# A change to a kernel

A Trainium2 kernel in raw Bass. Each change is traced through the code before it is run; then its result is given, and at the end why.

## The inputs

From the reference program:

~~~python
D_MODEL = 1024
BATCH = 1
SEQ = 1024
DEPTH = 1
DEC_BATCH = 8
DEC_SEQ = 8
PAST_LEN = 4096
PAGE_SIZE = 128
A_HEADS = 6
A_HEAD_DIM = 64
A_WIDTH = A_HEADS * A_HEAD_DIM
DECAY_LORA = 64
ICLR_LORA = 64
GATE_LORA = 128
A_COLS = 3 * A_WIDTH + DECAY_LORA + ICLR_LORA + GATE_LORA
B_HEADS = 6
B_NOPE_DIM = 64
B_ROPE_DIM = 32
B_V_DIM = 64
B_WIDTH = B_HEADS * B_V_DIM
KV_RANK = 256
ROPE_BASE = 10000.0
B_COLS = B_HEADS * (B_NOPE_DIM + B_ROPE_DIM) + KV_RANK + B_ROPE_DIM
Q_BLOCK = 128
C_GROUPS = 4
C_GROUP_DIM = 64
C_WIDTH = C_GROUPS * C_GROUP_DIM
POOL_WINDOWS = (2, 4, 8, 16)
POOL_PREFIX = 15
IN_COLS = A_COLS + B_COLS + C_WIDTH
D_FF = 2816
CONV_WIDTH = 3
NORM_EPS = 1e-6
GN_EPS = A_HEAD_DIM * 1e-5
kernel_name = 'hymba_rwkv7_mla_pool_convglu_step'
~~~

The reference program's inputs, by name, type and shape:

~~~text
x_prompt: float32 [1, 1024, 1024]
x_sample: float32 [8, 8, 1024]
cache_kv_latent: float32 [1, 320, 128, 256]
cache_k_rope: float32 [1, 320, 128, 32]
page_table: int32 [8, 32]
state_wkv: float32 [1, 8, 6, 64, 64]
state_shift: float32 [1, 8, 1408]
state_pool: float32 [1, 8, 15, 256]
state_conv: float32 [1, 8, 2, 2816]
norm_mix_g: float32 [1, 1024]
w_in: float32 [1, 1024, 2528]
mu_shift: float32 [1, 1408]
decay_w0: float32 [1, 384]
decay_w2: float32 [1, 64, 384]
iclr_a0: float32 [1, 384]
iclr_a2: float32 [1, 64, 384]
gate_g2: float32 [1, 128, 384]
k_k: float32 [1, 384]
k_a: float32 [1, 384]
r_k: float32 [1, 6, 64]
lnx_w: float32 [1, 384]
lnx_b: float32 [1, 384]
kv_norm_g: float32 [1, 256]
w_uk: float32 [1, 256, 6, 64]
w_uv: float32 [1, 256, 6, 64]
pool_w: float32 [1, 4, 64, 64]
pool_scale: float32 [1, 256]
w_out: float32 [1, 1024, 1024]
norm_ffn_g: float32 [1, 1024]
w_up: float32 [1, 1024, 5632]
conv_w: float32 [1, 3, 2816]
conv_b: float32 [1, 2816]
w_down: float32 [1, 2816, 1024]
norm_final_g: float32 [1024]
~~~

## The kernel

This version passes the check below. Parts that the changes do not touch are left out, as marked.

~~~python
from contextlib import ExitStack
import numpy as np
import concourse.bass as bass
from concourse import mybir
# ... lines 5 to 10 stand in the diff
P = 128
D = 1024
KD = D // P
SEQ = 1024
NB = 8
TS = 8
NS = NB * TS
T = SEQ + NS
TT = (T + P - 1) // P
TPAD = TT * P
NPAGE = 32
PAGE = 128
NPOOL = 320
H = 6
HD = 64
AW = H * HD
A_COLS = 3 * AW + 256
A_TILES = A_COLS // P
RANK = 256
ROPE = 32
# ... lines 31 to 36 left out
SCALE = float(HD + ROPE) ** -0.5
# ... lines 38 to 40 left out
NEG = -1e30
# ... lines 42 to 55 left out
def constants():
# ... lines 57 to 98 left out
    newmask = np.where(new, 0.0, NEG).astype(f).reshape(P, NB // 2 * NS)
    heads = np.zeros((P, 3, 32 + P), f)
    for m in range(3):
        for half in range(2):
            heads[HD * half:HD * half + HD, m, 2 * m + half] = 1.0
            heads[2 * m + half:96:32, m, 32 + HD * half:32 + HD * half + HD] = 1.0
    return {"c_heads": heads, "c_const": c, "c_rope": rope, "c_fresh": fresh, "c_newmask": newmask}
def build(nc, I, outs, upto="all"):
    (y_prompt, y_sample, kv_p, kr_p, wkv_p, shift_p, pool_p, conv_p, kv_s, kr_s, wkv_s, shift_s, pool_s,
     conv_s) = outs
    ctx = ExitStack()
    with ctx:
        def sb(name, words, dt=F32, parts=P):
            return ctx.enter_context(nc.sbuf_tensor(name, [parts, words], dt))
        stage_sems = []
        def sem(name):
            stage_sems.append(nc.alloc_semaphore(name))
            return stage_sems[-1]
# ... lines 117 to 122 left out
                               for n, k in (("w_in_in", 2), ("w_out_in", 2), ("w_ffn_in", 3)))
        def new_stage():
# ... lines 125 to 131 stand in the diff
        RC = RS + A_TILES * TPAD
        RW = RC + (NCONST + 7) // 8 * 8
        RM = RW + 4 * KD * P
        RK_ = RM + 1632
        WORK = 15296
        arena = sb("arena", RK_ + WORK)
        base = 16512
        def lay(name, word, words, dt=F32):
            assert word % 8 == 0 and word + words <= RK_ + WORK, (name, word, words)
# ... lines 141 to 145 left out
        wring = lay("weight_ring", RW, 4 * KD * P)
        small = lay("small", RM, 1632)
        work = lay("work", RK_, WORK)
# ... lines 149 to 163 left out
        ident, ones = C("ident"), C("ones")
        at = [0]
        def piece(n):
            at[0] += n
            assert at[0] <= 1632, at
            return small[:, at[0] - n:at[0]]
        vecs = piece(NVEC + 2)[:, 0:NVEC]
        shiftT = piece(A_TILES * NB).rearrange("p (m b) -> p m b", m=A_TILES)
        lnx = piece(6)
        poolT = piece(2 * 120).rearrange("p (m q) -> p m q", m=2)
# ... lines 174 to 182 stand in the diff
            return vecs[:, VEC[name][0] + k:VEC[name][0] + k + 1]
        def chain(eng, signal):
# ... lines 185 to 190 left out
        class Carve:
            def __init__(self, base=0):
                self.at = base
            def take(self, n):
                self.at += n
                assert self.at <= WORK, self.at
                return work[:, self.at - n:self.at]
# ... lines 198 to 200 left out
        w_in_raw = [tiled(work[:, WORK - (2 - i) * KD * P:][:, 0:KD * P]) for i in range(2)]
        c_hi = sem("norm_hi")
        STATES_AT = 4
        cw = Carve()
# ... lines 205 to 222 left out
        with nc.Block() as block:
# ... lines 224 to 249 left out
            def _(sp):
                for i in range(TT):
# ... lines 252 to 255 left out
                    src = I["x_prompt"][0, i * P:(i + 1) * P, :] if i < TT - 1 else \
                        I["x_sample"].rearrange("b t d -> (b t) d")
                    sp.dma_start(xin[i % XS][0:n, :], src).then_inc(s_x[i % XS], 16)
# ... lines 259 to 376 left out
        tiles += [([(A + m * P, P)], ("qn", m)) for m in range(3)]
        tiles += [([(A + 384, P)], ("rope", 0)), ([(A + 512, 64), (A + 832, 32)], ("rope", 1)),
                  ([(A + 576, P)], ("ckv", 0)), ([(A + 704, P)], ("ckv", 1))]
        cw = Carve()
        ckv = cw.take(2 * T).rearrange("p (k t) -> p k t", k=2)
        rp = cw.take(2 * T).rearrange("p (k t) -> p k t", k=2)
        qn = cw.take(3 * T).rearrange("p (k t) -> p k t", k=3)
# ... lines 384 to 415 left out
        with nc.Block() as block:
# ... lines 417 to 487 left out
            def _(dve):
                in_lo(dve, 0)
                in_lo(dve, 1)
                for m in range(A_TILES):
# ... lines 492 to 499 left out
                    dve.tensor_tensor(s_new, s_all[:, :, 0:TS], s_all[:, :, 1:], ALU.subtract).then_inc(diffed, 1)
# ... lines 501 to 505 left out
                    dve.scalar_tensor_tensor(out=s_new, in0=s_new, scalar=vec("mu_shift", m), in1=s_all[:, :, 1:],
                                             op0=ALU.mult, op1=ALU.add).then_inc(mixed, 1)
# ... lines 508 to 546 left out
        cw = Carve(mla_end)
        vnat = cw.take(8 * AW).rearrange("p (i c) -> p i c", i=8)
        at4 = [0]
        def free(n):
            at4[0] += n
            assert at4[0] <= 7936
# ... lines 553 to 562 left out
        cs = wring[:, 0:2 * T].rearrange("p (a t) -> p a t", a=2)
        rot_sin = wring[:, 2 * T:3 * T]
        w_uv = wring[:, 3 * T:3 * T + 768].rearrange("p (k c) -> p k c", k=2)
        spare = actA[:, 0:3 * T]
        w_uk = res[:, 7936:8704].rearrange("p (k c) -> p k c", k=2)
        s_cs, s_wk, c_sq, c_sum, c_rt, c_ri, c_n, r_mm, r_sin, r_cos, r_done = (
            sem("angles_in"), sem("w_latent_in"), sem("latent_squared"), sem("latent_summed"),
            sem("latent_root"), sem("latent_recip"), sem("latent_normed"), sem("rotated"), sem("sin_part"),
# ... lines 571 to 577 stand in the diff
            def _(sp):
                sp.dma_start(cs, I["c_rope"]).then_inc(s_cs, 16)
# ... lines 580 to 583 left out
                sp.dma_start(w_uk, I["w_uk"][0].rearrange("(k p) h d -> p k (h d)", p=P)).then_inc(s_wk, 16)
# ... lines 585 to 593 left out
                for i in range(0, TT - 1, 4):
                    sp.wait_ge(n_cp, i + 4)
                    rows = slice(i * P, (i + 4) * P)
                    for dst, cols in ((kv_p, slice(0, RANK)), (kr_p, slice(RANK, RANK + ROPE))):
                        sp.dma_start(dst[0, 0, rows, :].rearrange("(i p) c -> p i c", p=P),
                                     nat[:, i:i + 4, cols]).then_inc(s_nat, 16)
                sp.wait_ge(n_cp, TT)
                sp.dma_start(kv_s[0].rearrange("b t c -> (b t) c"), nat[0:NS, TT - 1, 0:RANK]).then_inc(s_nat, 16)
                sp.dma_start(kr_s[0].rearrange("b t c -> (b t) c"), nat[0:NS, TT - 1, RANK:]).then_inc(s_nat, 16)
                sp.wait_ge(s_po, 80)
            @block.scalar
            def _(act):
                nc.scalar.activation(sqc, ckv, ACT.Square).then_inc(c_sq, 1)
                for c, (t0, n) in enumerate(CH):
                    act.wait_ge(c_sum, c + 1)
                    nc.scalar.activation(rinv[:, t0:t0 + n], PS[c][:, 0:n], ACT.Sqrt, bias=epsc[:, 0:1],
                                         scale=1.0 / RANK).then_inc(c_rt, 1)
                act.wait_ge(po_t, 4)
                for q, n in enumerate((30, 120, 120, 99)):
                    dst = po_nat[0:n, q] if q < 3 else sh_nat[0:n, :]
                    nc.scalar.copy(dst, PS[6][0:n, q * P:q * P + P]).then_inc(po_cp, 1)
                for m in range(2):
                    for c, (t0, n) in enumerate(CH):
                        act.wait_ge(pool_mm, 3 * m + c + 1)
                        nc.scalar.activation(mixT[:, 6 + m, t0:t0 + n], PS[(3, 0)[m] + c][:, 0:n], ACT.Copy,
                                             scale=vec("pool_scale", m)).then_inc(pool_cp, 1)
                for i in range(8):
                    act.wait_ge(v_mm, i + 1)
                    nc.scalar.copy(vnat[:, i], PS[i % 2][:, 0:AW]).then_inc(v_cp, 1)
# ... lines 623 to 629 stand in the diff
                    m = P if a == 0 else 96
                    pool.wait_ge(r_mm, j + 1)
                    nc.gpsimd.tensor_tensor(rp[0:m, a, t0:t0 + n], rp[0:m, a, t0:t0 + n], cs[0:m, 0, t0:t0 + n],
                                            ALU.mult).then_inc(r_cos, 1)
                    pool.wait_ge(r_sin, j + 1)
# ... lines 635 to 643 stand in the diff
                for c, (t0, n) in enumerate(CH):
                    dve.wait_ge(c_rt, c + 1)
                    dve.reciprocal(rinv[:, t0:t0 + n], rinv[:, t0:t0 + n]).then_inc(c_ri, 1)
                    dve.wait_ge(c_ri, c + 1)
                    for k in range(2):
                        dve.scalar_tensor_tensor(out=ckv[:, k, t0:t0 + n], in0=ckv[:, k, t0:t0 + n],
                                                 scalar=vec("kv_norm_g", k), in1=rinv[:, t0:t0 + n],
                                                 op0=ALU.mult, op1=ALU.mult).then_inc(c_n, 1)
                for j, (a, c) in enumerate(rope_jobs):
                    t0, n = CH[c]
                    m = P if a == 0 else 96
                    dve.wait_ge(r_mm, j + 1)
                    if j >= 3:
# ... lines 657 to 670 stand in the diff
                for c, (t0, n) in enumerate(CH):
                    for k in range(2):
                        last = pe.matmul(PS[c][:, 0:n], ones, sqc[:, k, t0:t0 + n], start=(k == 0), stop=(k == 1))
                    last.then_inc(c_sum, 1)
                for q, src in enumerate((po_p, po_s[:, 0:120], po_s[:, 120:240], shift_out)):
                    if q == 3:
                        src = src.rearrange("p j m -> p (j m)")
                    n = src.shape[1]
                    pe.transpose(PS[6][0:n, q * P:q * P + P], src, ident).then_inc(po_t, 1)
# ... lines 680 to 703 left out
                def values(tiles):
                    for i in tiles:
                        pe.wait_ge(c_n, 2 * (i * P // CH[0][1]) + 2)
# ... lines 707 to 719 left out
                for i in range(TT):
                    n = rows_of(i)
                    pe.wait_ge(r_done, i * P // CH[0][1] + 1)
                    if i >= 2:
                        pe.wait_ge(n_cp, i - 1)
                    for k in range(2):
                        pe.transpose(PS[6 + i % 2][0:n, k * P:(k + 1) * P], ckv[:, k, i * P:i * P + n], ident)
                    pe.transpose(PS[6 + i % 2][0:n, 256:288], rp[64:96, 1, i * P:i * P + n],
                                 ident[64:96, 64:96]).then_inc(n_t, 1)
        if upto == "latent":
            return
        NX = NB // 2
        NG = NPAGE // 4
        NPT = NG + 1
        NL = 5
        EARLY = 2
        loads = [(x, g) for x in range(NX) for g in range(NG)]
        kslot = [res[:, i * 1024:(i + 1) * 1024] for i in range(6)]
        kslot += [wring[:, i * 1024:(i + 1) * 1024] for i in range(4)]
        krr = res[:, 6144:6144 + 2 * NL * P].rearrange("p (s c) -> p s c", s=2 * NL)
        pages = res[:, 7424:7680].bitcast(I32)
        newmask = res[:, 7680:7936].rearrange("p (x c) -> p x c", x=NX)
        kv_pages = I["cache_kv_latent"][0].rearrange("n (p r) c -> n p (r c)", r=4)
        kr_pages = I["cache_k_rope"][0].rearrange("n (p r) c -> n p (r c)", r=4)
        s_pg, s_nm = nc.alloc_semaphore("page_table_in"), nc.alloc_semaphore("tables_in")
        s_k = [[nc.alloc_semaphore(f"rows_in{f}{i}") for i in range(NL)] for f in range(2)]
        s_kx = [nc.alloc_semaphore(f"rope_rows_in{i}") for i in range(NL)]
        def step_of(j):
            return j // NG * NPT + j % NG
# ... lines 749 to 752 left out
        def load_rows(eng, j, f, pages_of=range(4)):
            slot = 2 * (j % NL) + f
# ... lines 755 to 767 left out
        cw = Carve(mla_end + 8 * AW)
# ... lines 769 to 808 left out
        def copy_weights(eng_copy, eng, u, f):
            q, b0 = units[u]
            n = min(4, pairs[q][1] + 1 - b0) * P
            eng.wait_ge(p_t[f], u + 1)
            if u >= 2:
                eng.wait_ge(o_mm, u - 1)
            eng_copy(probT[2 * (u % 2) + f][:, 0:n], PS[4 + f][:, 0:n]).then_inc(p_cp[f], 1)
# ... lines 816 to 824 left out
        with nc.Block() as block:
# ... lines 826 to 863 left out
                def take(use):
                    for kind, x in freed_by[use]:
                        if kind == "keys":
                            pe.wait_ge(keys_cp, 4 * (x + 1))
                        else:
                            pe.wait_ge(p_exp, x + 1)
# ... lines 870 to 941 left out
            def _(dve):
                def softmax_max(it):
                    (m, i), f = pairs[it // 2], it % 2
                    w = (i + 1) * P
                    bank = [PS[b] for b in banks_of["item", it]]
# ... lines 947 to 964 left out
                def recips(q):
                    two = slice(2 * q, 2 * q + 2)
                    dve.wait_ge(p_exp, 2 * q + 2)
                    src = stat_a[:, 2, two]
                    if pairs[q][1] >= 4:
                        dve.tensor_tensor(stat_a[:, 1, two], stat_a[:, 1, two], src, ALU.add).then_inc(p_sum, 1)
                        dve.wait_ge(p_sum, sum(1 for _, i in pairs[:q + 1] if i >= 4))
                        src = stat_a[:, 1, two]
                    dve.reciprocal(stat_a[:, 3, two], src).then_inc(p_rec, 2)
# ... lines 974 to 998 left out
            def _(act):
                def copy_keys(m):
                    for half, b in enumerate(banks_of["keys", m]):
                        act.wait_ge(keys_mm, 2 * m + half + 1)
                        for f in range(2):
                            rows = slice(HD * f, HD * f + HD)
                            nc.scalar.copy(kcat[2 * (m % 2) + f][rows, 512 * half:512 * half + 512],
                                           PS[b][rows, :]).then_inc(keys_cp, 1)
                def weights(it):
# ... lines 1008 to 1012 left out
                    for j, b in enumerate(banks_of["item", it]):
                        n = min(512, w - 512 * j)
                        ins = nc.scalar.activation(prob[it % 3][:, 512 * j:512 * j + n], PS[b][:, 0:n], ACT.Exp,
                                                   bias=stat_a[:, 0, it:it + 1], scale=SCALE,
                                                   accum_out=stat_a[:, 2 - j, it:it + 1])
                    ins.then_inc(p_exp, 1)
                copy_keys(0)
                weights(0)
                weights(1)
                for q in range(NQ):
                    if q + 1 < NQ:
                        if keys_before(q + 1) is not None:
                            copy_keys(keys_before(q + 1))
                        weights(2 * q + 2)
                    for n, u in enumerate(units_of[q]):
                        copy_weights(nc.scalar.copy, act, u, 1)
                        if n == 0 and q + 1 < NQ:
                            weights(2 * q + 3)
        if upto == "attn":
# ... lines 1032 to 1115 stand in the diff
        j_max, j_w, j_sum, j_acc, j_t, j_cp, j_ready = (sem("join_max"), sem("join_weights"), sem("join_sum"),
# ... lines 1117 to 1122 stand in the diff
                    if j >= NL:
                        eng.wait_ge(do_mm, step_of(j - NL) + 1)
# ... lines 1125 to 1129 left out
            @block.gpsimd
            def _(pool):
# ... lines 1132 to 1177 stand in the diff
                    if s >= 1:
# ... lines 1179 to 1278 stand in the diff
                    dve.wait_ge(j_max, 2 * x + 1)
                    dve.tensor_scalar(tot[:, x, 1:2], tot[:, x, 0:1], -SCALE, None, ALU.mult).then_inc(j_max, 1)
                def join_sum(x):
                    dve.wait_ge(j_w, x + 1)
                    dve.wait_ge(dp_exp, NPT * (x + 1))
                    dve.tensor_tensor(sums[:, x, :], sums[:, x, :], wts[:, x, :], ALU.mult).then_inc(j_sum, 1)
                    dve.wait_ge(j_sum, 3 * x + 1)
                    dve.tensor_reduce(tot[:, x, 2:3], sums[:, x, :], AX_X, ALU.add).then_inc(j_sum, 1)
                    dve.wait_ge(j_sum, 3 * x + 2)
                    dve.reciprocal(tot[:, x, 3:4], tot[:, x, 2:3]).then_inc(j_sum, 1)
                def join(x, parts):
# ... lines 1290 to 1292 left out
                    dve.wait_ge(do_cp, NPT * x + parts[-1] + 1)
                    for g in parts:
                        w = wts[:, x, g:g + 1]
                        if g == 0:
                            dve.tensor_scalar(o, part[:, x % 2, g, :], w, None, ALU.mult).then_inc(j_acc, 1)
                        else:
                            dve.wait_ge(j_acc, NPT * x + g)
                            dve.scalar_tensor_tensor(out=o, in0=part[:, x % 2, g, :], scalar=w, in1=o,
                                                     op0=ALU.mult, op1=ALU.add).then_inc(j_acc, 1)
                    if parts[-1] < NPT - 1:
                        return
# ... lines 1304 to 1321 stand in the diff
                        join_sum(x - 1)
                    if 2 <= g < JOINED and x >= 1:
                        join(x - 1, range(2 * (g - 2), min(2 * (g - 1), NPT)))
# ... lines 1325 to 1331 stand in the diff
                    r = HD * (h % 2)
                    dve.tensor_copy(mixT[r:r + HD, 3 + h // 2, SEQ:T],
# ... lines 1334 to 1354 stand in the diff
                                         scale=SCALE).then_inc(j_w, 1)
# ... lines 1356 to 1377 stand in the diff
            return
        new_stage()
        cw = Carve()
        AR = cw.take(3 * TT * 2 * P).rearrange("p (m i w t) -> p m i w t", m=3, i=TT, w=2)
        loop_base = cw.at
        fresh, lg, cum, dec, icl, kkn, k2 = (cw.take(TPAD) for _ in range(7))
        w2 = wring[:, 0:AW]
        g2 = wring[:, AW:2 * AW]
        prod, di = wring[:, 768:768 + TPAD], wring[:, 768 + TPAD:768 + 2 * TPAD]
        nch = SEQ // CHUNK
        dc = piece(3 * (nch + NB)).rearrange("p (m c) -> p m c", m=3)
# ... lines 1389 to 1396 left out
        heads_in = wring[:, 768 + 2 * TPAD:768 + 2 * TPAD + 480].rearrange("p (m c) -> p m c", m=3)
        norms = wring[:, 768 + 2 * TPAD + 480:768 + 2 * TPAD + 864]
# ... lines 1399 to 1403 left out
        with nc.Block() as block:
# ... lines 1405 to 1412 left out
            def _(act):
                for m in range(3):
                    nc.scalar.activation(sq_tmp[m], sT[:, 3 + m], ACT.Square, scale=vec("k_k", m)).then_inc(p_kk, 1)
# ... lines 1416 to 1419 left out
                for m in range(3):
# ... lines 1421 to 1423 left out
                    for w, dst in enumerate((lg, icl)):
                        for c, (t0, n) in enumerate(tch):
                            act.wait_ge(z_mm, 6 * m + 3 * w + c + 1)
                            nc.scalar.activation(dst[:, t0:t0 + n], PS[3 * w + c][:, 0:n], ACT.Tanh, scale=0.5,
                                                 bias=halves[:, 3 * w + m:3 * w + m + 1]).then_inc(p_tw, 1)
                        if w == 0:
                            act.wait_ge(p_tw, 6 * m + 3)
                            nc.scalar.activation(lg, lg, ACT.Identity, bias=ones[:, 0:1]).then_inc(p_t1, 1)
                    act.wait_ge(p_tw, 6 * m + 6)
                    nc.scalar.activation(k2, icl, ACT.Identity, scale=halves[:, 6 + m:7 + m],
                                         bias=halves[:, 9 + m:10 + m]).then_inc(p_k2, 1)
                    act.wait_ge(p_dve, 2 * m + 1)
                    nc.scalar.activation(dec, cum, ACT.Exp, scale=DECAY / 2).then_inc(p_ex, 1)
                    nc.scalar.activation(di, cum, ACT.Exp, scale=-DECAY / 2).then_inc(p_ex, 1)
                    act.wait_ge(p_dve, 2 * m + 2)
                    nc.scalar.activation(lg, lg, ACT.Exp, scale=DECAY / 2).then_inc(p_ex, 1)
# ... lines 1440 to 1449 left out
            def _(pe):
                pe.wait_ge(s_hd, 16)
                for m in range(3):
                    pe.wait_ge(p_kk, m + 1)
                    for c, (t0, n) in enumerate(tch):
                        last = pe.matmul(PS[7][32 * c:32 * c + 32, 0:n], heads_in[:, m, 0:32],
                                         sq_tmp[m][:, t0:t0 + n], start=(m == 0), stop=(m == 2),
                                         skip_group_check=True)
# ... lines 1458 to 1552 left out
        cw = Carve(loop_base)
# ... lines 1554 to 2006 left out
        cw = Carve(loop_base)
# ... lines 2008 to 2130 left out
        cw = Carve(KD * T)
# ... lines 2132 to 2275 left out
        cw = Carve(2 * G * T)
# ... lines 2277 to 2543 left out
~~~

## The check

Each version is built for the chip and then run in the instruction-level simulator with its race detector on. The run must end, and the outputs must be finite and agree with the reference within bounds. A version can fail by a data race, a semaphore race, a deadlock, NaN or inf, wrong values, a read of memory that it has not written, or a refusal by the build. The simulator fills memory that was never written with NaN and refuses most reads of bytes that still belong to an earlier tile.

## Change 1, to the kernel above

~~~diff
--- before.py
+++ after.py
@@ -5,6 +5,7 @@
 ALU = mybir.AluOpType
 ACT = mybir.ActivationFunctionType
 AX_X = mybir.AxisListType.X
+AX_XY = mybir.AxisListType.XY
 F32 = mybir.dt.float32
 F32R = mybir.dt.float32r
 I32 = mybir.dt.int32
@@ -125,7 +126,8 @@
             nc.clear_and_free_semaphores(list(stage_sems))
             stage_sems.clear()
             nc.all_engine_barrier()
-        PS = [ctx.enter_context(nc.psum_tensor(f"bank{i}", [P, 512], F32)) for i in range(8)]
+        banks8 = ctx.enter_context(nc.psum_tensor("bank", [P, 8 * 512], F32))
+        PS = [banks8[:, 512 * i:512 * (i + 1)] for i in range(8)]
         R0 = 0
         RA = R0 + KD * T
         RS = RA + KD * T
@@ -174,9 +176,8 @@
         convT = piece(FT * 16).rearrange("p (m q) -> p m q", m=FT)
         stat = piece(32)
         epsc = piece(4)
-        ckv_new = piece(RANK)[0:NS, :]
-        ckvT_new = piece(2 * NS).rearrange("p (k t) -> p k t", k=2)
-        krT_new = piece(NS)
+        ckv_new = piece(RANK + ROPE)[0:NS, :]
+        new_t = piece(RANK + ROPE)[0:NS, :]
         halves = piece(12)
         shift_out = piece(9 * A_TILES).rearrange("p (j m) -> p j m", m=A_TILES)
         def vec(name, k):
@@ -571,7 +572,6 @@
             sem("cos_part"), sem("rope_done"))
         v_mm, v_cp, n_t, n_cp = (sem("values_ready"), sem("values_copied"), sem("rows_turned"),
                                  sem("rows_copied"))
-        s_kn = sem("new_keys_cleared")
         rope_jobs = [(a, c) for a in (1, 0) for c in range(3)]
         with nc.Block() as block:
             @block.sync
@@ -623,7 +623,6 @@
             @block.gpsimd
             def _(pool):
                 nc.gpsimd.memset(pool_w, 0.0).then_inc(s_pw0, 1)
-                nc.gpsimd.memset(krT_new, 0.0).then_inc(s_kn, 1)
                 pool.wait_ge(s_cs, 16)
                 for j, (a, c) in enumerate(rope_jobs):
                     t0, n = CH[c]
@@ -635,9 +634,6 @@
                     pool.wait_ge(r_cos, j + 1)
                     nc.gpsimd.tensor_tensor(rp[0:m, a, t0:t0 + n], rp[0:m, a, t0:t0 + n], rot_sin[0:m, t0:t0 + n],
                                             ALU.add).then_inc(r_done, 1)
-                pool.wait_ge(r_done, 6)
-                pool.wait_ge(s_kn, 1)
-                nc.gpsimd.tensor_copy(krT_new[64:96, :], rp[64:96, 1, SEQ:T])
             @block.vector
             def _(dve):
                 dve.wait_ge(s_cs, 16)
@@ -657,14 +653,12 @@
                         dve.wait_ge(r_done, j - 2)
                     dve.tensor_tensor(rot_sin[0:m, t0:t0 + n], PS[3 + j % 3][0:m, 0:n], cs[0:m, 1, t0:t0 + n],
                                       ALU.mult).then_inc(r_sin, 1)
-                dve.wait_ge(c_n, 6)
-                dve.tensor_copy(ckvT_new, ckv[:, :, SEQ:T])
                 for i in range(TT):
                     n = rows_of(i)
                     dve.wait_ge(n_t, i + 1)
                     dve.tensor_copy(nat[0:n, i, :], PS[6 + i % 2][0:n, 0:288]).then_inc(n_cp, 1)
                     if i == TT - 1:
-                        dve.tensor_copy(ckv_new, PS[6 + i % 2][0:n, 0:RANK]).then_inc(n_cp, 1)
+                        dve.tensor_copy(ckv_new, PS[6 + i % 2][0:n, 0:RANK + ROPE]).then_inc(n_cp, 1)
             @block.tensor
             def _(pe):
                 pe.wait_ge(c_sq, 1)
@@ -1032,84 +1026,87 @@
             return
         new_stage()
         QN = NX * P
-        cw = Carve(WORK - 6 * QN)
-        q_lat = cw.take(2 * QN).rearrange("p (k q) -> p k q", k=2)
-        q_rope = cw.take(4 * QN).rearrange("p (r q) -> p r q", r=4)
-        w_ukT = wring[:, 0:3 * RANK].rearrange("p (m c) -> p m c", m=3)
-        s_q0, s_qr, wu_t, wu_cp, ql_mm = (sem("queries_cleared"), sem("rope_q_set"), sem("w_uk_turned"),
-                                          sem("w_ukT_copied"), sem("q_lat_ready"))
+        KB = RANK // 32 + 1
+        cw = Carve(WORK - KB * QN)
+        q_blk = cw.take(KB * QN).rearrange("p (b x f c) -> p b x f c", b=KB, x=NX, f=2)
+        w_uk_b = wring[:, 0:3 * 4 * RANK].rearrange("p (m b q c) -> p m b q c", m=3, b=KB - 1, q=4)
+        o_t = spare[:, 0:2 * QN].rearrange("p (k q) -> p k q", k=2)
+        s_q0, wu_t, wu_cp, ql_mm, s_nt = (
+            sem("queries_cleared"), sem("w_uk_turned"), sem("w_uk_blocks_copied"), sem("q_lat_ready"),
+            sem("new_keys_turned"))
         def by_half(ap, h):
             return ap.rearrange("p (x f c) -> p f x c", x=NX, f=2)[:, :, :, h * TS:(h + 1) * TS]
         def of_sample(ap):
             return ap.rearrange("p (f x t) -> p f x t", f=2, x=NX)
         with nc.Block() as block:
+            def rope_queries(eng_copy, groups):
+                for h in range(H):
+                    r0 = ROPE * (h % 4)
+                    for g in groups:
+                        dst = q_blk[ROPE * g:ROPE * (g + 1), KB - 1, :, :, h * TS:(h + 1) * TS]
+                        eng_copy(dst.rearrange("p x f c -> p f x c"), of_sample(rp[r0:r0 + ROPE, h // 4, SEQ:T]))
+            def latent_queries(eng_copy, h):
+                src = PS[h].rearrange("p (b f x t) -> p b f x t", b=KB - 1, f=2, x=NX)
+                for f in range(2):
+                    eng_copy(q_blk[:, 0:KB - 1, :, f, h * TS:(h + 1) * TS], src[:, :, f])
+            def spread_w(eng_copy, m):
+                src = PS[7 - m][:, 0:RANK].rearrange("p (b c) -> p b c", b=KB - 1)
+                return eng_copy(w_uk_b[:, m], src.unsqueeze(2).broadcast_to([P, KB - 1, 4, 32]))
             @block.gpsimd
             def _(pool):
-                nc.gpsimd.memset(q_rope[:, 2:4], 0.0).then_inc(s_q0, 1)
-                nc.gpsimd.memset(q_lat, 0.0).then_inc(s_q0, 1)
+                nc.gpsimd.memset(q_blk[:, :, :, :, H * TS:HD], 0.0).then_inc(s_q0, 1)
+                pool.wait_ge(s_q0, 1)
+                rope_queries(nc.gpsimd.tensor_copy, (2, 3))
             @block.tensor
             def _(pe):
                 for m in range(3):
                     for k in range(2):
-                        last = pe.transpose(PS[m][:, k * P:(k + 1) * P], w_uk[:, k, m * P:(m + 1) * P], ident)
-                last.then_inc(wu_t, 1)
-                pe.wait_ge(wu_cp, 3)
-                for h in range(H):
-                    r = HD * (h % 2)
-                    for k in range(2):
-                        last = pe.matmul(PS[4 + k + 2 * (h % 2)][:, (h // 2) * NS:(h // 2 + 1) * NS],
-                                         w_ukT[r:r + HD, h // 2, k * P:(k + 1) * P],
-                                         qn[r:r + HD, h // 2, SEQ:T], start=True, stop=True)
-                last.then_inc(ql_mm, 1)
-            def rope_queries(eng_copy, versions):
-                for h in range(H):
-                    r0 = ROPE * (h % 4)
-                    for r in versions:
-                        eng_copy(by_half(q_rope[ROPE * r:ROPE * (r + 1), r], h),
-                                 of_sample(rp[r0:r0 + ROPE, h // 4, SEQ:T]))
-            def latent_queries(eng_copy, k):
-                for h in range(H):
-                    eng_copy(by_half(q_lat[:, k], h),
-                             of_sample(PS[4 + k + 2 * (h % 2)][:, (h // 2) * NS:(h // 2 + 1) * NS]))
+                        pe.transpose(PS[7 - m][:, k * P:(k + 1) * P],
+                                     w_uk[:, k, m * P:(m + 1) * P], ident).then_inc(wu_t, 1)
+                for m in range(3):
+                    pe.wait_ge(wu_cp, m + 1)
+                    for b in range(KB - 1):
+                        for f in range(2):
+                            r = slice(HD * f, HD * f + HD)
+                            last = pe.matmul(PS[2 * m + f][:, b * NS:(b + 1) * NS],
+                                             w_uk_b[r, m, b].rearrange("p q c -> p (q c)"), qn[r, m, SEQ:T],
+                                             start=True, stop=True)
+                    last.then_inc(ql_mm, 1)
             @block.vector
             def _(dve):
-                dve.memset(q_rope[:, 0:2], 0.0).then_inc(s_qr, 1)
-                dve.wait_ge(wu_t, 1)
                 for m in range(3):
-                    dve.tensor_copy(w_ukT[:, m], PS[m][:, 0:RANK]).then_inc(wu_cp, 1)
-                dve.wait_ge(s_qr, 1)
-                rope_queries(dve.tensor_copy, (0, 1))
-                dve.wait_ge(ql_mm, 1)
-                dve.wait_ge(s_q0, 2)
-                latent_queries(dve.tensor_copy, 0)
+                    dve.wait_ge(wu_t, 2 * m + 2)
+                    spread_w(dve.tensor_copy, m).then_inc(wu_cp, 1)
+                dve.transpose(new_t, ckv_new).then_inc(s_nt, 1)
+                for m in range(3):
+                    dve.wait_ge(ql_mm, m + 1)
+                    latent_queries(dve.tensor_copy, 2 * m)
             @block.scalar
             def _(act):
-                act.wait_ge(s_q0, 1)
-                rope_queries(nc.scalar.copy, (2, 3))
-                act.wait_ge(ql_mm, 1)
-                act.wait_ge(s_q0, 2)
-                latent_queries(nc.scalar.copy, 1)
+                rope_queries(nc.scalar.copy, (0, 1))
+                for m in range(3):
+                    act.wait_ge(ql_mm, m + 1)
+                    latent_queries(nc.scalar.copy, 2 * m + 1)
         if upto == "queries":
             return
         new_stage()
         cw = Carve()
-        keyT = cw.take(2 * 2 * 2 * 512).rearrange("p (s f k c) -> p s f k c", s=2, f=2, k=2)
-        krT = cw.take(2 * 2 * P).rearrange("p (s f c) -> p s f c", s=2, f=2)
-        pr = cw.take(2 * 512).rearrange("p (s c) -> p s c", s=2)
-        prT = cw.take(2 * 4 * P).rearrange("p (s c) -> p s c", s=2)
+        KT = 4 * RANK + P
+        key_t = cw.take(2 * 2 * KT).rearrange("p (s f c) -> p s f c", s=2, f=2)
+        pr = spare[:, 2 * QN:2 * QN + 2 * 512].rearrange("p (s c) -> p s c", s=2)
+        prT = spare[:, 2 * QN + 2 * 512:2 * QN + 4 * 512].rearrange("p (s c) -> p s c", s=2)
         part = cw.take(2 * NPT * RANK).rearrange("p (s g c) -> p s g c", s=2, g=NPT)
         o_nat = cw.take(2 * RANK).rearrange("p (s c) -> p s c", s=2)
         mx, bias, sums, wts = (cw.take(NX * NPT).rearrange("p (x g) -> p x g", x=NX) for _ in range(4))
         tot = cw.take(NX * 4).rearrange("p (x a) -> p x a", x=NX)
-        assert cw.at <= WORK - 6 * QN, cw.at
+        assert cw.at <= WORK - KB * QN, cw.at
         w_uv2 = res[:, 7936:8704].rearrange("p (k c) -> p k c", k=2)
         steps = [(x, g) for x in range(NX) for g in range(NPT)]
         NSTEP = len(steps)
         JOINED = 2 + (NPT + 1) // 2
         assert JOINED < NG
-        (k_t, k_cpa, k_cpb, ds_mm, ds_mask, ds_max, ds_bias, dp_exp, dp_t, dp_cp, do_mm, do_cp) = (
-            sem("rows_turned2"), sem("keysT_copied_a"),
-            sem("keysT_copied_b"), sem("dscores_ready"), sem("dscores_masked"), sem("dscores_max"),
+        (k_t, ds_mm, ds_mask, ds_max, ds_bias, dp_exp, dp_t, dp_cp, do_mm, do_cp) = (
+            sem("keys_turned"), sem("dscores_ready"), sem("dscores_masked"), sem("dscores_max"),
             sem("dscores_bias"), sem("dweights_ready"), sem("dweights_turned"), sem("dweightsT_copied"),
             sem("dparts_ready"), sem("dparts_copied"))
         s_uv = sem("w_uv_in")
@@ -1117,6 +1114,11 @@
                                                         sem("join_steps"), sem("joined_turned"),
                                                         sem("joined_copied"), sem("joined"))
         y_mm = sem("decode_values_ready")
+        def scores_of(s):
+            x, g = steps[s]
+            n, w = (4, P) if g < NG else (2, 32)
+            by_bank = banks8[:, 0:n * 512].rearrange("p (q w) -> p q w", q=n)
+            return by_bank[:, :, P * (s % 2):P * (s % 2) + w]
         with nc.Block() as block:
             def all_loads(eng, f):
                 for j in range(EARLY, len(loads)):
@@ -1132,46 +1134,28 @@
                 all_loads(pool, 1)
             @block.tensor
             def _(pe):
-                def turn_keys(j, f):
-                    slot = 2 * (j % NL) + f
-                    pe.wait_ge(s_k[f][j % NL], (128, 112)[f] * (j // NL + 1))
-                    if f == 1:
-                        pe.wait_ge(s_kx[j % NL], 16 * (j // NL + 1))
-                    n = 2 * j + f
-                    if n >= 1:
-                        pe.wait_ge(k_cpa, n)
-                        pe.wait_ge(k_cpb, 2 * n)
-                    rows = kslot[slot].rearrange("p (r c) -> p r c", r=4)
-                    for k in range(2):
-                        for r in range(4):
-                            pe.transpose(PS[k][:, r * P:(r + 1) * P], rows[:, r, k * P:(k + 1) * P], ident)
-                    pe.transpose(PS[2][:, 0:P], krr[:, slot, :], ident).then_inc(k_t, 1)
                 def dscores(s):
                     x, g = steps[s]
-                    bank = PS[3 + s % 2]
                     if s >= 2:
                         pe.wait_ge(dp_exp, s - 1)
-                    q = [(slice(HD * f, HD * f + HD), slice(x * P + HD * f, x * P + HD * f + HD)) for f in range(2)]
                     if g < NG:
                         j = x * NG + g
-                        pe.wait_ge(k_cpa, 2 * j + 2)
-                        pe.wait_ge(k_cpb, 4 * j + 4)
-                        for r in range(4):
-                            for f, (out, cols) in enumerate(q):
-                                pe.matmul(bank[out, r * P:(r + 1) * P], q_rope[:, r, cols], krT[:, j % 2, f, :],
-                                          start=(r == 0), stop=False, skip_group_check=True)
-                        for k in range(2):
-                            for f, (out, cols) in enumerate(q):
-                                last = pe.matmul(bank[out, :], q_lat[:, k, cols], keyT[:, j % 2, f, k, :],
-                                                 start=False, stop=(k == 1), skip_group_check=True)
-                    else:
-                        for k in range(2):
-                            for out, cols in q:
-                                pe.matmul(bank[out, 0:NS], q_lat[:, k, cols], ckvT_new[:, k], start=(k == 0),
-                                          stop=False, skip_group_check=True)
-                        for out, cols in q:
-                            last = pe.matmul(bank[out, 0:NS], q_rope[:, 2, cols], krT_new, start=False, stop=True,
-                                             skip_group_check=True)
+                        pe.wait_ge(k_t, 2 * j + 2)
+                    for b in range(KB):
+                        for q in range(4 if g < NG else 2):
+                            rows = slice(32 * q, 32 * q + 32)
+                            for f in range(2):
+                                out = PS[q][HD * f:HD * f + HD, P * (s % 2):P * (s % 2) + P]
+                                if g < NG and b < KB - 1:
+                                    keys = key_t[rows, j % 2, f, 0:4 * RANK].rearrange("p (r c) -> p r c", r=4)
+                                    keys = keys[:, :, 32 * b:32 * b + 32]
+                                    out = out.rearrange("p (r c) -> p r c", r=4)
+                                elif g < NG:
+                                    keys = key_t[rows, j % 2, f, 4 * RANK:KT]
+                                else:
+                                    keys, out = new_t[rows, 32 * b:32 * b + 32], out[:, 0:32]
+                                last = pe.matmul(out, q_blk[rows, b, x, f, :], keys, start=(b == 0),
+                                                 stop=(b == KB - 1), skip_group_check=True)
                     last.then_inc(ds_mm, 1)
                 def turn_weights(s):
                     pe.wait_ge(dp_exp, s + 1)
@@ -1179,100 +1163,80 @@
                         pe.wait_ge(dp_cp, s)
                     if steps[s][1] < NG:
                         for r in range(4):
-                            last = pe.transpose(PS[5][:, r * P:(r + 1) * P], pr[:, s % 2, r * P:(r + 1) * P], ident)
+                            last = pe.transpose(PS[4][:, r * P:(r + 1) * P], pr[:, s % 2, r * P:(r + 1) * P], ident)
                     else:
-                        last = pe.transpose(PS[5][0:NS, 0:P], pr[:, s % 2, 0:NS], ident)
+                        last = pe.transpose(PS[4][0:NS, 0:P], pr[:, s % 2, 0:NS], ident)
                     last.then_inc(dp_t, 1)
-                def dvalues(s, part_of):
+                def dvalues(s):
                     x, g = steps[s]
                     bank = PS[6 + s % 2]
-                    if part_of == 0:
-                        pe.wait_ge(dp_cp, s + 1)
-                        if s >= 2:
-                            pe.wait_ge(do_cp, s - 1)
+                    pe.wait_ge(dp_cp, s + 1)
+                    if s >= 2:
+                        pe.wait_ge(do_cp, s - 1)
                     if g < NG:
                         j = x * NG + g
-                        for r in (2 * part_of, 2 * part_of + 1):
+                        for r in range(4):
                             for f in range(2):
                                 rows = kslot[2 * (j % NL) + f]
                                 last = pe.matmul(bank[HD * f:HD * f + HD, 0:RANK],
                                                  prT[:, s % 2, r * P + HD * f:r * P + HD * f + HD],
                                                  rows[:, r * RANK:(r + 1) * RANK], start=(r == 0), stop=(r == 3),
                                                  skip_group_check=True)
-                    elif part_of == 1:
-                        last = pe.matmul(bank[:, 0:RANK], prT[0:NS, s % 2, 0:P], ckv_new, start=True, stop=True)
-                    if part_of == 1:
-                        last.then_inc(do_mm, 1)
+                    else:
+                        last = pe.matmul(bank[:, 0:RANK], prT[0:NS, s % 2, 0:P], ckv_new[:, 0:RANK], start=True,
+                                         stop=True)
+                    last.then_inc(do_mm, 1)
                 def turn_joined(x):
                     pe.wait_ge(j_ready, x + 1)
                     if x >= 1:
                         pe.wait_ge(j_cp, x)
                     for k in range(2):
-                        last = pe.transpose(PS[2][:, P + k * P:P + (k + 1) * P],
+                        last = pe.transpose(PS[5][:, k * P:(k + 1) * P],
                                             o_nat[:, x % 2, k * P:(k + 1) * P], ident)
                     last.then_inc(j_t, 1)
-                pe.wait_ge(s_nm, 16)
-                turn_keys(0, 0)
-                turn_keys(0, 1)
                 for s in range(NSTEP):
                     x, g = steps[s]
-                    following = s + 1 < NSTEP and steps[s + 1][1] < NG and steps[s + 1]
                     dscores(s)
                     if g == JOINED and x >= 1:
                         turn_joined(x - 1)
-                        pe.wait_ge(j_cp, x)
-                    if following:
-                        turn_keys(following[0] * NG + following[1], 0)
                     if s >= 1:
-                        dvalues(s - 1, 0)
-                    if following:
-                        turn_keys(following[0] * NG + following[1], 1)
+                        dvalues(s - 1)
                     turn_weights(s)
-                    if s >= 1:
-                        dvalues(s - 1, 1)
-                for half in range(2):
-                    dvalues(NSTEP - 1, half)
+                dvalues(NSTEP - 1)
                 turn_joined(NX - 1)
                 pe.wait_ge(j_cp, NX)
                 pe.wait_ge(s_uv, 16)
                 for h in range(H):
                     r = HD * (h % 2)
                     for k in range(2):
-                        rhs = by_half(q_lat[:, k], h)
+                        rhs = by_half(o_t[:, k], h)
                         last = pe.matmul(of_sample(PS[h % 2][r:r + HD, (h // 2) * NS:(h // 2 + 1) * NS]),
                                          w_uv2[:, k, h * HD:(h + 1) * HD], rhs, start=(k == 0), stop=(k == 1))
                 last.then_inc(y_mm, 1)
             @block.vector
             def _(dve):
-                def copy_keys(j, f):
-                    dve.wait_ge(k_t, 2 * j + f + 1)
+                def turn_keys(j):
                     if j >= 2:
                         dve.wait_ge(ds_mm, step_of(j - 2) + 1)
-                    dve.tensor_copy(keyT[:, j % 2, f, 0, :], PS[0][:, :]).then_inc(k_cpa, 1)
-                def copy_weights(s):
-                    dve.wait_ge(dp_t, s + 1)
-                    if s >= 2:
-                        dve.wait_ge(do_mm, s - 1)
-                    n, w = (P, 4 * P) if steps[s][1] < NG else (NS, P)
-                    dve.tensor_copy(prT[0:n, s % 2, 0:w], PS[5][0:n, 0:w]).then_inc(dp_cp, 1)
+                    for f in range(2):
+                        slot = 2 * (j % NL) + f
+                        dve.wait_ge(s_k[f][j % NL], (128, 112)[f] * (j // NL + 1))
+                        if f == 1:
+                            dve.wait_ge(s_kx[j % NL], 16 * (j // NL + 1))
+                        dve.transpose(key_t[:, j % 2, f, 0:4 * RANK], kslot[slot])
+                        dve.transpose(key_t[:, j % 2, f, 4 * RANK:KT], krr[:, slot, :]).then_inc(k_t, 1)
                 def softmax_max(s):
                     x, g = steps[s]
-                    w = 512 if g < NG else NS
-                    bank = PS[3 + s % 2]
                     dve.wait_ge(ds_mm, s + 1)
+                    src = scores_of(s)
                     if g == NG:
-                        dve.tensor_tensor(bank[:, 0:NS], bank[:, 0:NS], newmask[:, x], ALU.add).then_inc(ds_mask, 1)
+                        dve.tensor_tensor(src, src, newmask[:, x].rearrange("p (q c) -> p q c", q=2), ALU.add
+                                          ).then_inc(ds_mask, 1)
                         dve.wait_ge(ds_mask, x + 1)
-                    dve.tensor_reduce(mx[:, x, g:g + 1], bank[:, 0:w], AX_X, ALU.max).then_inc(ds_max, 1)
+                    dve.tensor_reduce(mx[:, x, g:g + 1], src, AX_XY, ALU.max).then_inc(ds_max, 1)
                     dve.wait_ge(ds_max, s + 1)
                     dve.tensor_scalar(bias[:, x, g:g + 1], mx[:, x, g:g + 1], -SCALE, None, ALU.mult
                                       ).then_inc(ds_bias, 1)
-                def copy_part(s):
-                    x, g = steps[s]
-                    dve.wait_ge(do_mm, s + 1)
-                    if g == 0 and x >= 2:
-                        dve.wait_ge(j_ready, x - 1)
-                    dve.tensor_copy(part[:, x % 2, g, :], PS[6 + s % 2][:, 0:RANK]).then_inc(do_cp, 1)
                 def join_max(x):
                     dve.wait_ge(ds_max, NPT * (x + 1))
                     dve.tensor_reduce(tot[:, x, 0:1], mx[:, x, :], AX_X, ALU.max).then_inc(j_max, 1)
@@ -1304,18 +1268,14 @@
                     dve.wait_ge(j_acc, NPT * (x + 1))
                     dve.wait_ge(j_sum, 3 * x + 3)
                     dve.tensor_scalar(o, o, tot[:, x, 3:4], None, ALU.mult).then_inc(j_ready, 1)
-                copy_keys(0, 0)
-                copy_keys(0, 1)
+                dve.wait_ge(s_nm, 16)
+                turn_keys(0)
+                turn_keys(1)
                 for s in range(NSTEP):
                     x, g = steps[s]
-                    following = s + 1 < NSTEP and steps[s + 1][1] < NG and steps[s + 1]
                     softmax_max(s)
-                    for half in range(2):
-                        if following:
-                            copy_keys(following[0] * NG + following[1], half)
-                    copy_weights(s)
-                    if s >= 1:
-                        copy_part(s - 1)
+                    if g < NG and x * NG + g + 2 < len(loads):
+                        turn_keys(x * NG + g + 2)
                     if g == 1 and x >= 1:
                         join_max(x - 1)
                     if g == 2 and x >= 1:
@@ -1325,7 +1285,6 @@
                 join_max(NX - 1)
                 join_sum(NX - 1)
                 join(NX - 1, range(NPT - 1))
-                copy_part(NSTEP - 1)
                 join(NX - 1, range(NPT - 1, NPT))
                 dve.wait_ge(y_mm, 1)
                 for h in range(H):
@@ -1334,21 +1293,31 @@
                                     PS[h % 2][r:r + HD, (h // 2) * NS:(h // 2 + 1) * NS])
             @block.scalar
             def _(act):
-                def copy_keys(j, f):
-                    act.wait_ge(k_t, 2 * j + f + 1)
-                    if j >= 2:
-                        act.wait_ge(ds_mm, step_of(j - 2) + 1)
-                    nc.scalar.copy(keyT[:, j % 2, f, 1, :], PS[1][:, :]).then_inc(k_cpb, 1)
-                    nc.scalar.copy(krT[:, j % 2, f, :], PS[2][:, 0:P]).then_inc(k_cpb, 1)
                 def exps(s):
                     x, g = steps[s]
-                    w = 512 if g < NG else NS
                     act.wait_ge(ds_bias, s + 1)
                     if s >= 2:
                         act.wait_ge(dp_t, s - 1)
-                    nc.scalar.activation(pr[:, s % 2, 0:w], PS[3 + s % 2][:, 0:w], ACT.Exp,
-                                         bias=bias[:, x, g:g + 1], scale=SCALE,
+                    if g < NG:
+                        dst = pr[:, s % 2, :].rearrange("p (r q c) -> p q r c", r=4, q=4)
+                        src = banks8[:, 0:4 * 512].rearrange("p (q w) -> p q w", q=4)
+                        src = src[:, :, P * (s % 2):P * (s % 2) + P].rearrange("p q (r c) -> p q r c", r=4)
+                    else:
+                        dst, src = pr[:, s % 2, 0:NS].rearrange("p (q c) -> p q c", q=2), scores_of(s)
+                    nc.scalar.activation(dst, src, ACT.Exp, bias=bias[:, x, g:g + 1], scale=SCALE,
                                          accum_out=sums[:, x, g:g + 1]).then_inc(dp_exp, 1)
+                def copy_weights(s):
+                    act.wait_ge(dp_t, s + 1)
+                    if s >= 2:
+                        act.wait_ge(do_mm, s - 1)
+                    n, w = (P, 4 * P) if steps[s][1] < NG else (NS, P)
+                    nc.scalar.copy(prT[0:n, s % 2, 0:w], PS[4][0:n, 0:w]).then_inc(dp_cp, 1)
+                def copy_part(s):
+                    x, g = steps[s]
+                    act.wait_ge(do_mm, s + 1)
+                    if g == 0 and x >= 2:
+                        act.wait_ge(j_ready, x - 1)
+                    nc.scalar.copy(part[:, x % 2, g, :], PS[6 + s % 2][:, 0:RANK]).then_inc(do_cp, 1)
                 def join_weights(x):
                     act.wait_ge(j_max, 2 * x + 2)
                     nc.scalar.activation(wts[:, x, :], mx[:, x, :], ACT.Exp, bias=tot[:, x, 1:2],
@@ -1356,22 +1325,19 @@
                 def copy_joined(x):
                     act.wait_ge(j_t, x + 1)
                     for k in range(2):
-                        ins = nc.scalar.copy(q_lat[:, k, x * P:(x + 1) * P], PS[2][:, P + k * P:P + (k + 1) * P])
+                        ins = nc.scalar.copy(o_t[:, k, x * P:(x + 1) * P], PS[5][:, k * P:(k + 1) * P])
                     ins.then_inc(j_cp, 1)
-                copy_keys(0, 0)
-                copy_keys(0, 1)
                 for s in range(NSTEP):
                     x, g = steps[s]
-                    following = s + 1 < NSTEP and steps[s + 1][1] < NG and steps[s + 1]
+                    exps(s)
                     if g == JOINED and x >= 1:
                         copy_joined(x - 1)
-                    if following:
-                        copy_keys(following[0] * NG + following[1], 0)
-                    exps(s)
-                    if following:
-                        copy_keys(following[0] * NG + following[1], 1)
+                    if s >= 1:
+                        copy_part(s - 1)
+                    copy_weights(s)
                     if g == 1 and x >= 1:
                         join_weights(x - 1)
+                copy_part(NSTEP - 1)
                 join_weights(NX - 1)
                 copy_joined(NX - 1)
         if upto == "decode":
~~~

### Trace

1. Hunks in order:
   - `AX_XY` is added.
   - The eight `bank{i}` tensors become slices of one `banks8`.
   - Small pieces: `ckv_new` grows to 288 words, `new_t` is new, `ckvT_new` and `krT_new` go.
   - Latent stage: `s_kn`, the `krT_new` memset and copy, and the `ckvT_new` copy go. `ckv_new` is copied 288 wide.
   - Query stage: `q_blk` (KB=9), `w_uk_b` and `o_t` in `spare`; transposes go to banks 7, 6, 5 and products to banks 0–5; `s_nt` is new.
   - Decode stage: `key_t` comes from VectorE transposes; `pr` and `prT` move to `spare`; scores use banks 0–3, weight transposes bank 4, joins bank 5, parts banks 6/7. The counters `k_cpa` and `k_cpb` go. `copy_weights` and `copy_part` move to ScalarE.

2. Banks. 8*512 fp32 is 16 KiB per partition, the whole of PSUM. `PS[i]` starts at 2 KiB*i, so every matmul output shown stays in one bank. Closed.

3. Small space: 448 words out, 576 in, so 128 more against `assert at[0] <= 1632`. `NVEC`, `CHUNK` and possible left-out pieces prevent a total. The deciding lines are left out; no finding can rest there.

4. `ckv_new`. For i=8, `PS[6][0:64, 0:288]` holds 256 latent columns and the rope columns written at `256:288`. `n_t` is on the last transpose, and the DVE waits for 9. Who still reads `krT_new` or `ckvT_new`? Their printed readers in `dscores` are replaced.

5. Does `q_blk` land on live data? It starts at 15296-4608 = 10688. `ckv`, `rp` and `qn` take 2176+2176+3264 = 7616 words. If `mla_end` is that sum, `vnat` ends at 7616+3072 = 10688; the `mla_end` line is left out. `rp` and `qn` lie below 7616 anyway. `w_uk_b` takes wring words 0–3071; kslots 6–9 share these, but j=0,1 use slots 0–3 in `res`, and later loads stand in the next block, after `new_stage()`.

6. Query stage order. m=0: transposes into bank 7 give `wu_t` 2; the DVE waits 2, spreads, and `wu_cp` becomes 1. The PE then writes banks 0 and 1. m=2 writes banks 4 and 5, and bank 5 held the m=2 transpose: is it still being read? `pe.wait_ge(wu_cp, 3)` follows that read. Row halves f=0 and f=1 are different row tiles but use different banks, as the Trainium skill's PSUM page demands.

7. Query layout. `w_uk_b[r, m, b]` repeats 32 latent columns four times, giving 128 output partitions: each quadrant has dims 32b+i. Columns b*64 + (f,x,t) fill exactly 512. Head h=2m+f is in bank h. `latent_queries` reads [P,8,4,8] and writes the same shape. Is every `q_blk` word written? Columns 0–47 of b=0..7 by DVE/ACT; b=8 quadrants 0,1 by ACT and 2,3 by Pool; columns 48–63 by the memset. Most of the Pool rope copies start input and output in different quadrants; both are SBUF, and the Trainium skill states no ban on that. The memset and the concurrent ACT copies touch disjoint columns.

8. Key transpose. VectorE works in 32×32 blocks, as the skill's Vector page states. `key_t[32q+i, r*256+32b+j]` is row-slot 32q+j, dim 32b+i. The slice `keys[:, :, 32b:32b+32]` gives (r, c) in [32,4,32], matching the [64,4,32] output. The rope block, 4*32 columns, gives the same (r, c) order. `new_t[32q+i, 32b+j]` is token 32q+j, dim 32b+i; 288/32 = 9 = KB. Both operands' rows are the same quadrant.

9. Row tiles q=0..3 each write `PS[q]`; f halves share a bank on different partitions. Is the other parity still needed, or being read? The PE runs `dscores(s)`, `dvalues(s-1)`, `turn_weights(s)` with `pe.wait_ge(dp_exp, s + 1)`, then `dscores(s+1)`. So exps(s) is over, and before it `ds_bias`, hence mask and reduce. At s=0 the next `dscores` follows `dp_exp` 1; at s=17 it follows 18. The bank conflict suspicion is closed by that wait.

10. Softmax shapes. g<8: [P,4,128] reduced over XY. g=8: [P,2,32], mask [P,64] split the same. Exp writes `pr` at r*128+32q+c, the key's slot order, which `turn_weights` reads per r. The Exp's operands have at most three free dims.

11. `key_t` reuse. At s for j, `turn_keys(j+2)` waits `ds_mm` step_of(j)+1 = s+1, met already by `softmax_max`. j=0,1 need no wait; the last trip turns j=31 at j=29. PE needs `k_t` 2j+2, two increments per j. Only the second transpose signals; VectorE's queue is strict FIFO, and `DRAIN` means the next operation starts after the pipe empties, so its completion covers the first.

12. Were load waits lost with PE's `turn_keys`? `dvalues` now has no `s_k` wait of its own, but `dp_cp` follows `dp_exp`, `ds_mm`, `k_t`, and the DVE's `s_k`/`s_kx` waits. Reloading a slot waits `do_mm` of j-5, which comes after that slot's transposes by the same chain.

13. Deadlock. Step s: ACT exps(s), `copy_part(s-1)` (needs `do_mm` s), `copy_weights(s)` (needs `dp_t` s+1). PE: `dvalues(s-1)` needs `dp_cp` s from ACT step s-1, and `do_cp` s-2, also earlier. At g=7, x=1, `turn_joined(0)` needs `j_ready` 1, finished by DVE at g=6; `copy_joined(0)` follows on ACT. DVE's join at g=2 needs `do_cp` up to part 1, long past. `copy_part` at x=2, g=0 needs `j_ready` 1. At the tail, `copy_part(35)` precedes `join_weights(3)`; DVE's `join_max(3)` needs only `ds_max`. No cycle.

14. Bank 5 and parts. `turn_joined(x)` waits `j_cp` x before rewriting. Bank 4 is guarded by `dp_cp` s, banks 6/7 by `do_cp` s-1, `prT` by `do_mm` s-1, `pr` by `dp_t` s-1.

15. Space: `cw` takes 4608+4608+512+144+16 = 9888 ≤ 10688. `spare` use ends at 3072 of 3264; `pr`, `prT` and `o_t` do not overlap. If `mixT` shares `actA`, its blocks 0–2 are what `spare` covers, and decode writes blocks 3–5; the definition is left out.

16. Final values: `by_half(o_t[:, k], h)` uses the (x,f,c) layout copied by `copy_joined`; PE waits `j_cp` 4 and writes banks 0/1 after the last exps. Closed.

17. Forecast: no fault was traced. The riskiest access is the shared score banks across step parity, closed by `pe.wait_ge(dp_exp, s + 1)` in `turn_weights`. Residual doubt is the small-piece total and operand rules outside the printed lines. A pass is expected.

Verdict before the run: it passes the check (chance of passing: 77 in 100).

### Result

The version passed the check. It also gave the right result on a Trainium2 chip.

## Why change 1 passed

A near version failed with a data race:

~~~text
PsumBankConflict: PSUM bank conflict (core 0): DVE READ(bank) and the earlier PE WRITE(bank) both use PSUM bank 6, partitions 0-31, and nothing orders them: the earlier instruction is PE instruction #2267 and engine DVE is only synchronized with PE instructions through #2265.
Prior Instruction I-5309 :  PE Matmult out=[dt.float32@bank_set+3456:[[4096, 128], [1, 128]]] in=[dt.float32@constants_52_set:[[1516, 128], [1, 128]], dt.float32@residualT_49_set+8448:[[8704, 128], [1, 128]]] start_tensor_calc=True stop_tensor_calc=True is_transpose=True tile_size=(128, 128) tile_position=(0, 0)  update:S[w_uk_turned]++1
[cut]
~~~

From that version to this one:

~~~diff
--- before.py
+++ after.py
@@ -1051,5 +1051,5 @@
                     eng_copy(q_blk[:, 0:KB - 1, :, f, h * TS:(h + 1) * TS], src[:, :, f])
             def spread_w(eng_copy, m):
-                src = PS[6 + m // 2][:, (m % 2) * RANK:(m % 2 + 1) * RANK].rearrange("p (b c) -> p b c", b=KB - 1)
+                src = PS[7 - m][:, 0:RANK].rearrange("p (b c) -> p b c", b=KB - 1)
                 return eng_copy(w_uk_b[:, m], src.unsqueeze(2).broadcast_to([P, KB - 1, 4, 32]))
             @block.gpsimd
@@ -1062,5 +1062,5 @@
                 for m in range(3):
                     for k in range(2):
-                        pe.transpose(PS[6 + m // 2][:, (m % 2) * RANK + k * P:(m % 2) * RANK + (k + 1) * P],
+                        pe.transpose(PS[7 - m][:, k * P:(k + 1) * P],
                                      w_uk[:, k, m * P:(m + 1) * P], ident).then_inc(wu_t, 1)
                 for m in range(3):
~~~

The place most easily broken is the pipelining of the `w_uk` transposes. The old code signalled `wu_t` once, after all six transposes, so no VectorE read could overlap one. The change adds `.then_inc(wu_t, 1)` to each transpose, and VectorE waits only `2 * m + 2` before `spread_w`. At m=0 that is 2, while PE may still be transposing m=1. The line `src = PS[7 - m][:, 0:RANK]`, with the matching PE output, gives m=0, 1, 2 banks 7, 6, 5, so the read and the later transposes never share a bank.

The near version used `PS[6 + m // 2]`: m=0 and m=1 shared bank 6 in different columns. The message's output offset 3456 is 6*512 + 384, which is m=1, k=1. VectorE's wait of 2 reaches PE #2265, the m=0, k=1 transpose; #2267 is two transposes later. The named read is therefore likely the m=0 spread; the message prints only the PE instruction.

The deciding rule, from the Trainium skill's PSUM page and the message, is that two engines need ordering per bank and 32-partition quadrant, even on disjoint columns.

Bank 5 is reused by the m=2 product; `pe.wait_ge(wu_cp, m + 1)`, 3 there, orders that write after the spread.

The trace in hindsight. The forecast was right. The nearest step is 6: it closed the reuse of bank 5, but did not ask whether VectorE's read of one m meets PE's transposes of the next. That was the near version's fault.

Step 5, "kslots 6–9 share these", is false: words 0–3071 of `wring` are kslots 6, 7 and 8, and kslot 9 begins at 3072. Step 11, "the next operation starts after the pipe empties", is false as a rule: the Vector page says an instruction that is not held starts earlier, and that this DRAIN is no data-visibility fence.

Steps 3, 5 and 15 left totals or placements to left-out lines; the pass settles those for this build and simulator run, and the chip gave the right result too.

To carry over. When one wait for a whole group of PE writes into PSUM is split into a wait per item, check that no item still being written shares a bank and quadrant with the item the other engine may already read, whatever the columns.
